# A change to a kernel

A Trainium2 kernel in Tile. Each change is traced through the code before it is run; then its result is given, and at the end why.

## The inputs

From the reference program:

~~~python
D_MODEL = 1024
BATCH = 1
SEQ = 512
DEPTH = 2
GRID_W = 64
CTX_LEN = 256
FOUR_GROUPS = 4
FOUR_GC = D_MODEL // 8
FOUR_WIDTH = FOUR_GROUPS * FOUR_GC
NA_HEADS = 8
NA_HEAD_DIM = D_MODEL // 16
NA_WIDTH = NA_HEADS * NA_HEAD_DIM
NA_WIN_ROWS = 8
NA_WIN_COLS = 16
POOL_SIZES = (2, 4, 8, 16)
POOL_GC = D_MODEL // len(POOL_SIZES)
MLP_HIDDEN = 4 * D_MODEL
N_MOD = 6
RMS_EPS = 1e-6
N_EVEN = (DEPTH + 1) // 2
N_ODD = DEPTH // 2
DEPTH_2 = 1
MEM_LEN = 256
HEAD_DIM = 64
NSA_HEADS = D_MODEL // 128
NSA_KV_HEADS = NSA_HEADS // 4
NSA_GROUP = NSA_HEADS // NSA_KV_HEADS
NSA_WIDTH = NSA_HEADS * HEAD_DIM
NSA_KV_WIDTH = NSA_KV_HEADS * HEAD_DIM
CMP_BLOCK = 32
CMP_STRIDE = 16
CMP_HIDDEN = 2 * HEAD_DIM
SLC_BLOCK = 64
N_SELECT = 8
WINDOW = 256
NSA_QBLOCK = SLC_BLOCK
GLA_HEADS = 4
GLA_DK = 64
GLA_DV = 128
GLA_KEY_WIDTH = GLA_HEADS * GLA_DK
GLA_VAL_WIDTH = GLA_HEADS * GLA_DV
GLA_GATE_RANK = 16
GLA_TAU = 16.0
GLA_CHUNK = 64
XATTN_HEADS = 4
XATTN_HEAD_DIM = 128
def setup_inputs(seed=0):
    out = dict(first_inputs(seed))
    for name, value in second_inputs(seed + 1).items():
        if name != "x":
            out[name + "_2"] = value
    return out
def setup_inputs(seed=0):
    import zlib
    import numpy as np
    out = dict(_drawn_inputs(seed))
    spreads = {}
    factors = {'norm1_g': 5.687,
     'q_norm_g': 8.0,
     'k_norm_g': 8.0,
     'rpb': 8.0,
     'ln_mix_g_2': 7.952,
     'nsa_gate_b_2': 8.0,
     'cmp_pos_k_2': 8.0,
     'cmp_w1_k_2': 6.755,
     'cmp_w2_k_2': 6.883,
     'cmp_pos_v_2': 7.015,
     'gla_b_alpha_2': 4.514,
     'gla_norm_g_2': 8.0,
     'ln_x_g_2': 8.0,
     'ln_mem_g_2': 8.0,
     'ln_ffn_g_2': 20.102,
     'conv_b_2': 26.399,
     'ln_final_g_2': 7.958}
    for name, (base, spread) in spreads.items():
        noise = np.random.default_rng([zlib.crc32(name.encode()), seed]).standard_normal(out[name].shape)
        drawn = base * np.exp(spread * noise) if base else spread * noise
        out[name] = __import__('jax').numpy.asarray(drawn.astype(out[name].dtype))
    for name, factor in factors.items():
        out[name] = (out[name] * factor).astype(out[name].dtype)
    return out
~~~

## The kernel

This version passes the check below. Parts that the changes do not touch are left out, as marked.

~~~python
import numpy as np
import concourse.bass as bass
import concourse.bacc as bacc
import concourse.tile as tile
from concourse import mybir
from concourse.bass_utils import run_bass_kernel_spmd
F32 = mybir.dt.float32
F32R = mybir.dt.float32r
I32 = mybir.dt.int32
AF = mybir.ActivationFunctionType
OP = mybir.AluOpType
AX = mybir.AxisListType
P = 128
T = 512
D = 1024
KT = D // P
EPS = 1e-6
MASKED = -1e30
PAGES = 58
WIDE = 528
WORK = 11
PERM = (np.arange(64)[:, None] + 64 * np.arange(8)[None, :]).reshape(-1)
def _cols(v):
    return np.ascontiguousarray(v.reshape(-1, P).T)
def _chunks(w, width):
    k, n = w.shape
    return np.ascontiguousarray(
        w.reshape(k // P, P, n // width, width).transpose(2, 1, 0, 3)).reshape(n // width, P, -1)
class _Vec:
    def __init__(self):
        self.at, self.n = {}, 0
    def add(self, name, n):
        self.at[name] = (self.n, n)
        self.n += n
VEC = _Vec()
# ... lines 36 to 43 left out
    ident = np.eye(P)
# ... lines 45 to 89 left out
def _layout(x, c, ctx, c_ctx, w_mod, b_mod, norm1_g, norm2_g, w_in_even, w_four, q_norm_g, k_norm_g,
# ... lines 91 to 116 left out
    at = np.cumsum([0, 512, 768, 24, 256, 256, 512, 512, 16, 2048])
    qa, kv, ga, qb, kb, vb, rb, al, mg = [w[:, at[i]:at[i + 1]] for i in range(9)]
    order = [0, 4, 1, 5, 2, 6, 3, 7]
# ... lines 120 to 129 left out
    for s, w1, w2 in (("k", cmp_w1_k_2, cmp_w2_k_2), ("v", cmp_w1_v_2, cmp_w2_v_2)):
# ... lines 131 to 146 left out
    def put(name, m):
        s, n = VEC.at[name]
        vec[:, s:s + n] = m
# ... lines 150 to 160 left out
    put("q_scale", np.concatenate([np.tile(0.125 / slopes[:4], (64, 1)), np.tile(0.125 / slopes[4:], (64, 1))]))
    a["vec"] = vec
    return {n: np.ascontiguousarray(m) for n, m in a.items()}
class Kernel:
    def __init__(self, tc, a, out, stack, dbg=None, stop=None):
        self.tc, self.nc, self.a, self.out, self.dbg = tc, tc.nc, a, out, dbg
        self.count = 0
        pool = lambda n, **k: stack.enter_context(tc.tile_pool(name=n, bufs=1, **k))
        self.const = pool("const")
        self.wpool = pool("weights")
        self.pages = pool("pages")
        self.small = pool("small")
        self.psum = pool("psum", space=bass.MemoryType.PSUM)
        self.dram = pool("dram", space=bass.MemoryType.DRAM)
        self.stop = stop
    def name(self, s):
        self.count += 1
        return f"{s}_{self.count}"
    def page(self, s, dtype=F32):
        return self.pages.tile([P, WIDE], dtype, tag="pg", bufs=PAGES, name=self.name(s))[:, :512]
    def wide(self, s, dtype=F32):
        return self.pages.tile([P, WIDE], dtype, tag="wk", bufs=WORK, name=self.name(s))
    def work(self, s, dtype=F32):
        return self.wide(s, dtype)[:, :512]
    def ps(self, s="mm", bufs=3):
        return self.psum.tile([P, 512], F32, tag=s, bufs=bufs, name=self.name("ps" + s))
    def ps_s(self):
        return self.ps("s", 2)
    def ps_t(self):
        return self.ps("t", 2)
    def ps_v(self):
        return self.ps("v", 1)
    def tiny(self, n, s=None):
        tag, bufs = (s, 1) if s else ("ty", 40)
        return self.small.tile([P, n], F32, tag=tag, bufs=bufs, name=self.name(s or "ty"))
    def v(self, name, i=0, n=1):
        s = VEC.at[name][0] + i
        return self.vec[:, s:s + n]
    def load(self, src, n):
        raw = self.wpool.tile([P, 2048], F32, tag="raw", bufs=3, name=self.name("raw"))
        self.last = self.nc.sync.dma_start(raw[:, :n], src).ins
        return raw
    def fetch(self, dst, src):
        with self.tc.issue_after(self.last):
            self.nc.sync.dma_start(dst, src)
    def split(self, raw, n):
        hi = self.wpool.tile([P, 2048], F32R, tag="hi", bufs=2, name=self.name("whi"))
        lo = self.wpool.tile([P, 2048], F32R, tag="lo", bufs=2, name=self.name("wlo"))
        self.nc.scalar.copy(hi[:, :n], raw[:, :n])
        self.nc.vector.tensor_tensor(lo[:, :n], raw[:, :n], hi[:, :n].bitcast(F32), OP.subtract)
        return hi, lo
    def weights(self, src, k, width):
        n = k * width
        hi, lo = self.split(self.load(src, n), n)
        return tuple(w[:, :n].rearrange("p (k c) -> p k c", k=k) for w in (hi, lo))
    def mm3(self, ps, a, b, first, last):
        mm = self.nc.tensor.matmul
        mm(ps, a[0], b[0], start=first, stop=False)
        mm(ps, a[0], b[1], start=False, stop=False)
        mm(ps, a[1], b[0], start=False, stop=last)
    def dense(self, w, acts, evac, width=256, n0=0, tokens=512, order=None):
        k = len(acts)
        order = order or list(range(k))
        for n in range(width // P):
            ps = self.ps()
            for e, i in enumerate(order):
                cut = lambda x: x[:, i, n * P:(n + 1) * P]
                self.mm3(ps[:, :tokens], (cut(w[0]), cut(w[1])), acts[i], e == 0, e == k - 1)
            evac(n0 + n, ps)
    def hilo(self, src, hi=None, lo=None):
        nc = self.nc
        shape = src.shape
        hi = hi if hi is not None else self.page("hi", F32R)[:, :shape[-1]]
        lo = lo if lo is not None else self.page("lo", F32R)[:, :shape[-1]]
        nc.scalar.copy(hi, src)
        nc.vector.tensor_tensor(lo, src, hi.bitcast(F32), OP.subtract)
        return hi, lo
    def rsqrt(self, ps, n, scale):
        nc = self.nc
        x, y, t = self.tiny(n), self.tiny(n), self.tiny(n)
        nc.vector.tensor_scalar(x, ps, scale, EPS, OP.mult, OP.add)
        nc.vector.tensor_scalar(y.bitcast(I32), x.bitcast(I32), -0.5, 1597463007.0, OP.mult, OP.add)
        for s in (1.0, 0.25, 1.0 / 16):
            nc.vector.tensor_tensor(t, y, y, OP.mult)
            nc.vector.scalar_tensor_tensor(t, t, s, x, OP.mult, OP.mult)
            nc.vector.scalar_tensor_tensor(y, t, -3.0, y, OP.add, OP.mult)
        nc.vector.tensor_scalar(y, y, -0.125, None, OP.mult)
        return y
    def rms_tokens(self, tiles, width=512):
        nc = self.nc
        acc = self.page("acc")[:, :width]
        for i, t in enumerate(tiles):
            if i == 0:
                nc.scalar.square(acc, t)
            else:
                s = self.work("sq")[:, :width]
                nc.scalar.square(s, t)
                nc.vector.tensor_tensor(acc, acc, s, OP.add)
        return acc
    def rstd_tokens(self, acc, tokens):
        ps = self.ps()
        n = tokens // P
        for j in range(n):
            self.nc.tensor.matmul(ps[:, j:j + 1], acc[:, j * P:(j + 1) * P], self.ones, start=True, stop=True)
        return self.rsqrt(ps[:, :n], n, 1.0 / D)
    def spread(self, r, tokens):
        ps = self.ps()
        for j in range(tokens // P):
            self.nc.tensor.matmul(ps[:, j * P:(j + 1) * P], r[:, j:j + 1].to_broadcast([P, P]), self.ident,
                                  start=True, stop=True)
        return ps
    def norm(self, tiles, keep=True):
        r = self.rstd_tokens(self.rms_tokens(tiles), 512)
        ps = self.spread(r, 512)
        if not keep:
            return r, ps
        row = self.page("row")
        self.nc.scalar.copy(row, ps)
        return r, row
    def halves(self, n):
        out = []
        for _ in range(n // 2):
            hi, lo = self.page("hh", F32R), self.page("hl", F32R)
            out += [(hi[:, :256], lo[:, :256]), (hi[:, 256:], lo[:, 256:])]
        return out
    def modulated(self, h, row, gain, shift, dst=None):
        nc = self.nc
        t = self.work("mt")[:, :h.shape[-1]]
        nc.vector.scalar_tensor_tensor(t, h, gain, row, OP.mult, OP.mult)
        hi, lo = dst or (self.page("uh", F32R), self.page("ul", F32R))
        nc.scalar.activation(hi, t, AF.Identity, bias=shift)
        nc.vector.scalar_tensor_tensor(lo, t, shift, hi.bitcast(F32), OP.add, OP.subtract)
        return hi, lo
    def gained(self, h, gain):
        nc = self.nc
        hi, lo = self.page("uh", F32R), self.page("ul", F32R)
        nc.scalar.activation(hi, h, AF.Copy, scale=gain)
        nc.vector.scalar_tensor_tensor(lo, h, gain, hi.bitcast(F32), OP.mult, OP.subtract)
        return hi, lo
    def wide_rsqrt(self, ms, n):
        nc = self.nc
        y, t = self.work("wy")[:, :n], self.work("wt")[:, :n]
        nc.scalar.activation(y, ms, AF.Ln, bias=self.eps)
        nc.scalar.activation(y, y, AF.Exp, scale=-0.5)
        nc.scalar.square(t, y)
        nc.vector.scalar_tensor_tensor(t, ms, EPS, t, OP.add, OP.mult)
        nc.vector.scalar_tensor_tensor(y, t, -3.0, y, OP.add, OP.mult)
        return y
    def setup(self):
        nc = self.nc
        self.vec = self.const.tile([P, VEC.n], F32, name="vec")
        nc.sync.dma_start(self.vec, self.a["vec"])
        self.x = []
        for i in range(KT):
            t = self.page("x")
            nc.sync.dma_start(t, self.a["x"][i])
            self.x.append(t)
        sm = self.const.tile([P, 256], F32, name="ksmall")
        nc.sync.dma_start(sm, self.a["k_small"])
        self.ident, self.block = sm[:, :P], sm[:, P:]
        self.ones = self.const.tile([P, 1], F32, name="ones")
        nc.vector.memset(self.ones, 1.0)
        self.ones_e = self.const.tile([P, P], F32, name="ones_e")
        nc.vector.memset(self.ones_e, 1.0 / P)
        self.eps = self.const.tile([P, 1], F32, name="eps")
        nc.vector.memset(self.eps, EPS)
        self.glamask = self.const.tile([P, P], F32, name="glamask")
        nc.sync.dma_start(self.glamask, self.a["k_gla"][:, :P])
        self.modv = self.const.tile([P, 96], F32, name="modv")
        self.modc = self.const.tile([P, 16], F32, name="modc")
        self.gains = self.const.tile([P, 48], F32, name="gains")
        s = self.const.tile([P, 8, 2], F32, name="silu_c")
        e = self.tiny(16, "e16")
        both = self.v("c", 0, 16)
        nc.scalar.activation(e, both, AF.Exp, scale=-1.0)
        nc.vector.tensor_scalar(e, e, 1.0, None, OP.add)
        nc.vector.reciprocal(e, e)
        nc.vector.tensor_tensor(s.rearrange("p k w -> p w k"), both.rearrange("p (w k) -> p w k", w=2),
                                e.rearrange("p (w k) -> p w k", w=2), OP.mult)
        self.silu = s
    def mod_first(self):
# ... lines 342 to 358 left out
        self.cgain = self.const.tile([P, 8], F32, name="cgain")
# ... lines 360 to 363 left out
    def mod_rest(self, g):
        nc = self.nc
        acc = [self.page("macc"), self.page("macc")]
        for kq in range(4):
            raw = self.load(self.a["w_mod_b"][4 * g + kq], 2048).rearrange("p (k c) -> p k c", k=2)
            for k in range(2):
                s = self.silu[:, 2 * kq + k, 0:1]
                for h in range(2):
                    w = raw[:, k, h * 512:(h + 1) * 512]
                    if kq == 0 and k == 0:
                        nc.vector.tensor_scalar(acc[h], w, s, None, OP.mult)
                    else:
                        nc.vector.scalar_tensor_tensor(acc[h], w, s, acc[h], OP.mult, OP.add)
        line = self.dram.tile([1024], F32, tag="line", bufs=4, name=self.name("line"))
        for h in range(2):
            ps = self.ps()
            nc.tensor.matmul(ps[0:1, :], self.ones, acc[h], start=True, stop=True)
            row = self.work("mrow")
            nc.scalar.copy(row[0:1, :], ps[0:1, :])
            nc.gpsimd.dma_start(line[h * 512:(h + 1) * 512].rearrange("(o c) -> o c", o=1), row[0:1, :])
        got = self.tiny(8)
        nc.gpsimd.dma_start(got, line.rearrange("(t p) -> p t", p=P))
        s = 16 + 8 * g
        nc.vector.tensor_tensor(self.modv[:, s:s + 8], got, self.v("b_mod", s, 8), OP.add)
        l, part = divmod(g + 2, 6)
        if part in (1, 4):
            name, at = ("norm1", 8 * l) if part == 1 else ("norm2", 16 + 8 * l)
            nc.vector.scalar_tensor_tensor(self.gains[:, at:at + 8], self.modv[:, s:s + 8], 1.0,
                                           self.v(name, 8 * l, 8), OP.add, OP.mult)
    def mv(self, l, part, i):
        s = 48 * l + 8 * part + i
        return self.modv[:, s:s + 1]
    def gain(self, which, l, i):
        s = 16 * which + 8 * l + i
        return self.gains[:, s:s + 1]
    def layer0_mixer(self):
# ... lines 400 to 416 left out
        for cc in range(2):
# ... lines 418 to 427 left out
        def keep_f(n, ps):
            f[n] = self.hilo(ps)
        for cc in range(2):
# ... lines 431 to 463 left out
        for i in range(4):
            got = {}
            self.mod_rest(i)
            def head_norm(raw, ps, n, gain, scale, what):
                sq = self.work("hsq")[:, :n]
                nc.scalar.square(sq, ps[:, :n])
                nc.scalar.copy(raw[:, :n], ps[:, :n])
                ms = self.ps()
                nc.tensor.matmul(ms[:, :n], self.block, sq, start=True, stop=True)
                r = self.wide_rsqrt(ms[:, :n], n)
                nc.vector.tensor_scalar(raw[:, :n], raw[:, :n], gain, -0.5 * scale, OP.mult, OP.mult)
                nc.vector.tensor_tensor(raw[:, :n], raw[:, :n], r, OP.mult)
                got[what] = raw
            w = self.weights(self.a["w_in1"][4 + i], KT, 256)
            self.dense(w, uc, lambda n, ps: head_norm(self.page("kc"), ps, 256, self.v("k_g"), 1.0, "c"),
                       width=P, tokens=256)
            self.dense(w, u, lambda n, ps: head_norm(self.page("qk"), ps, 512, self.v("q_g" if n else "k_g"),
                                                     0.125 if n else 1.0, n))
            qh, kh, ch = got[1], got[0], got["c"]
            if i == 0:
                self.dump("q0", [qh]); self.dump("k0", [kh]); self.dump("kc0", [ch[:, :256]])
            pv = self.ps_v()
            for hh in range(2):
                h = 2 * i + hh
                rows = slice(64 * hh, 64 * hh + 64)
                win = self.work("rpb")
                src = self.a["rpb"]
                self.fetch(win[:, :265], bass.AP(tensor=src.tensor, offset=src.offset + 465 * h,
                                                 ap=[[1, 16], [31, 8], [1, 265]]))
                ps = self.ps()
                wv = win[:, :265]
                moving = bass.AP(tensor=wv.tensor, offset=wv.offset, ap=[wv.ap[0], [1, 48], [31, 8]])
                nc.tensor.matmul(ps[:, :384], anti, moving, start=True, stop=True)
                b = [self.page("nb"), self.page("nb")]
                nc.vector.tensor_tensor(b[0][:, :384], ps[:, :384], masks[0][:, :384], OP.add)
# ... lines 499 to 507 left out
        for i in range(KT):
            self.fetch(x[i], self.a["x"][i])
        def evac(n, ps):
            nc.vector.scalar_tensor_tensor(x[n], ps, self.mv(0, 2, n), x[n], OP.mult, OP.add)
        for cc in range(4):
            self.dense(self.weights(self.a["w_out1"][cc], KT, 256), y, evac, n0=2 * cc)
        self.dump("hm0", x)
        return x
    def to_keys(self, p, parts):
        nc = self.nc
        out = []
        for s in range(0, len(parts), 4):
            some = parts[s:s + 4]
            ps = self.ps_t()
            for e, src in enumerate(some):
                n = src.shape[-1]
                nc.tensor.transpose(ps[:n, e * P:(e + 1) * P], src, self.ident)
            sb = self.work("pt")
            n = len(some) * P
            full = [e for e, src in enumerate(some) if src.shape[-1] == P]
            m = len(full) * P
            eng = nc.scalar.copy if (s // 4) % 2 == 0 else nc.vector.tensor_copy
            if m:
                eng(sb[:, :m], ps[:, :m])
            if len(full) < len(some):
                k = some[-1].shape[-1]
                eng(sb[:k, m:m + P], ps[:k, m:m + P])
            out += [sb[:src.shape[-1], e * P:(e + 1) * P] for e, src in enumerate(some)]
        return out
    def na_unit(self, j, h, rows, qh, kh, ch, vals, cvals, bias, k0, n, pv):
        nc = self.nc
        qj = qh[rows, j * P:(j + 1) * P]
        sw, sc = self.ps_s(), self.ps_s()
        w = n * P
        nc.tensor.matmul(sw[:, :w], qj, kh[rows, k0 * P:k0 * P + w], start=True, stop=True)
        nc.tensor.matmul(sc[:, :256], qj, ch[rows, :256], start=True, stop=True)
        pw, pc = self.work("pw"), self.work("pc")
        m = self.tiny(4)
        nc.vector.tensor_tensor_reduce(pw[:, :w], sw[:, :w], bias, 1.0, -3e38, OP.add, OP.max, m[:, 0:1])
        nc.vector.reduce_max(m[:, 1:2], sc[:, :256], AX.X)
        nm, r = self.tiny(1), self.tiny(1)
        nc.vector.tensor_scalar(nm, m[:, 0:1], m[:, 1:2], -1.0, OP.max, OP.mult)
        nc.scalar.activation(pw[:, :w], pw[:, :w], AF.Exp, bias=nm, accum_out=m[:, 2:3])
        nc.scalar.activation(pc[:, :256], sc[:, :256], AF.Exp, bias=nm, accum_out=m[:, 3:4])
        nc.vector.tensor_tensor(r, m[:, 2:3], m[:, 3:4], OP.add)
        nc.vector.reciprocal(r, r)
        nc.vector.tensor_scalar(pw[:, :w], pw[:, :w], r, None, OP.mult)
        nc.vector.tensor_scalar(pc[:, :256], pc[:, :256], r, None, OP.mult)
        parts = [pw[:, e * P:(e + 1) * P] for e in range(n)] + [pc[:, :P], pc[:, P:256]]
        pts = self.to_keys(None, parts)
        vs = [vals[k0 + e] for e in range(n)] + cvals
        for e, (pt, vv) in enumerate(zip(pts, vs)):
            nc.tensor.matmul(pv[rows, j * P:(j + 1) * P], vv[:, h * 64:(h + 1) * 64], pt,
                             start=e == 0, stop=e == len(pts) - 1)
    def mlp(self, l, h, to_natural=False):
        nc = self.nc
        _, row = self.norm(h, keep=False)
        u = [self.modulated(h[i], row, self.gain(1, l, i), self.mv(l, 3, i)) for i in range(KT)]
        out = h
        for g in range(4):
            hid = [None] * 8
            def act(n, ps):
                r, q = self.work("relu"), self.work("rsq")
                nc.scalar.activation(r, ps, AF.Relu)
                nc.vector.tensor_tensor(q, r, r, OP.mult)
                hid[n] = self.hilo(q)
            for cc in range(4):
                self.dense(self.weights(self.a["w_mlp1"][l, 4 * g + cc], KT, 256), u, act, n0=2 * cc)
            last = to_natural and g == 3
            if last:
                out = [None] * KT
            def add(n, ps):
                s = self.mv(l, 5, n)
                if last:
                    out[n] = self.page("hn")
                    dst = out[n].rearrange("p (r c) -> p c r", r=8)
                    grid = lambda t: t.rearrange("p (c r) -> p c r", r=8)
                    nc.vector.scalar_tensor_tensor(dst, grid(ps), s, grid(h[n]), OP.mult, OP.add)
                else:
                    nc.vector.scalar_tensor_tensor(h[n], ps, s, h[n], OP.mult, OP.add)
            for cc in range(4):
                self.dense(self.weights(self.a["w_mlp2"][l, g, cc], KT, 256), hid, add, n0=2 * cc)
        return out
    def layer1_mixer(self, h):
        nc = self.nc
        ip = self.tiny(64, "ip")
        nc.sync.dma_start(ip, self.a["k_pool"])
        ps8 = self.tiny(8, "psg")
        nc.vector.tensor_tensor(ps8, self.v("pool_scale", 0, 8), self.modv[:, 48 + 16:48 + 24], OP.mult)
        _, row = self.norm(h, keep=False)
        pooled = []
        for i in range(KT):
            g = i // 2
            w = (2, 4, 8, 16)[g]
            t = self.work("mt")
            nc.vector.scalar_tensor_tensor(t, h[i], self.gain(0, 1, i), row, OP.mult, OP.mult)
            up = self.wide("up")
            nc.vector.memset(up[:, 0:8], 0.0)
            nc.vector.memset(up[:, 520:528], 0.0)
            nc.scalar.activation(up[:, 8:520], t, AF.Identity, bias=self.mv(1, 0, i))
            u = up[:, 8:520]
            a, m = up, 1
            base, n = 8, 512
            cur = up
            length = 528
            eng = nc.gpsimd if g == 3 else nc.vector
            off = 0
            while m < w:
                nxt = self.wide("sm")
                if m == 1:
                    lo, hi = 1, 528
                    eng.tensor_tensor(nxt[:, 1:528], cur[:, 0:527], cur[:, 1:528], OP.add)
                    first, end = 1, 528
                else:
                    s = m // 2
                    eng.tensor_tensor(nxt[:, first + s:end - s], cur[:, first:end - 2 * s],
                                      cur[:, first + 2 * s:end], OP.add)
                    first, end = first + s, end - s
                cur, m = nxt, 2 * m
            s = cur[:, 8:520]
            po = self.work("po")
            nc.vector.scalar_tensor_tensor(po, s, 1.0 / w, u, OP.mult, OP.subtract)
            k = w // 2
            edge = self.tiny(16, "edge")
            nc.vector.tensor_tensor(edge[:, :k], s[:, :k], ip[:, 16 * g:16 * g + k], OP.mult)
            nc.vector.tensor_tensor(po[:, :k], edge[:, :k], u[:, :k], OP.subtract)
            if k > 1:
                nc.vector.tensor_tensor(edge[:, 8:8 + k], s[:, 512 - k:], ip[:, 16 * g + 8:16 * g + 8 + k], OP.mult)
                nc.vector.tensor_tensor(po[:, 512 - k:], edge[:, 8:8 + k], u[:, 512 - k:], OP.subtract)
            if i in (0, 3, 5, 7):
                self.dump(f"pool{i}", [po])
            pooled.append(self.hilo(po))
        w = self.weights(self.a["w_pool"][0], 8, 256)
        for g in range(4):
            for n in range(2):
                ps = self.ps()
                for k in range(2):
                    cut = lambda t: t[:, 2 * g + k, n * P:(n + 1) * P]
                    self.mm3(ps, (cut(w[0]), cut(w[1])), pooled[2 * g + k], k == 0, k == 1)
                o = 2 * g + n
                nc.vector.scalar_tensor_tensor(h[o], ps, ps8[:, o:o + 1], h[o], OP.mult, OP.add)
        self.dump("hm1", h)
    def memory(self):
        nc = self.nc
        mx = []
        for i in range(4):
            t = self.page("mem")
            self.fetch(t, self.a["mem"][i])
            mx += [t[:, :256], t[:, 256:]]
        acc = self.rms_tokens(mx, 256)
        r = self.rstd_tokens(acc, 256)
        ps = self.spread(r, 256)
        row = self.page("mrow")
        nc.scalar.copy(row[:, :256], ps[:, :256])
        rs = self.tiny(2, "memr")
        nc.vector.tensor_copy(rs, r)
        acts = self.halves(KT)
        for i, (hi, lo) in enumerate(acts):
            g = self.v("ln_mem", i)
            nc.scalar.activation(hi, mx[i], AF.Copy, scale=g)
            nc.vector.scalar_tensor_tensor(lo, mx[i], g, hi.bitcast(F32), OP.mult, OP.subtract)
        self.mem_k = [self.page("memk"), self.page("memk")]
        self.mem_v = [self.page("memv"), self.page("memv")]
        def key(n, ps):
            nc.vector.tensor_tensor(self.mem_k[n // 2][:, (n % 2) * 256:(n % 2) * 256 + 256], ps[:, :256],
                                    row[:, :256], OP.mult)
        for cc in range(2):
            self.dense(self.weights(self.a["w_xkv"][cc], KT, 256), acts, key, n0=2 * cc, tokens=256)
        for cc in range(2):
            w = self.weights(self.a["w_xkv"][2 + cc], KT, 256)
            for j in range(2):
                ps = self.ps()
                for k in range(KT):
                    cut = lambda t: t[:, j * P:(j + 1) * P]
                    self.mm3(ps[:, :256], (cut(acts[k][0]), cut(acts[k][1])), (w[0][:, k], w[1][:, k]),
                             k == 0, k == KT - 1)
                nc.scalar.activation(self.mem_v[j][:, cc * 256:(cc + 1) * 256], ps[:, :256], AF.Copy,
                                     scale=rs[:, j:j + 1])
    def mixer2(self, x):
# ... lines 687 to 689 left out
        kept = self.dram.tile([KT, P, T], F32, name="kept")
# ... lines 691 to 699 left out
        def keep(name):
            def evac(n, ps):
                t = self.page(name)
                nc.vector.tensor_tensor(t, ps, row, OP.mult)
                feats[name, n] = t
            return evac
        def w_in2(i):
            return self.weights(self.a["w_in2"][i], KT, 256)
# ... lines 708 to 723 left out
        def keep_q(n, ps):
            t = self.page("q")
            nc.vector.scalar_tensor_tensor(t, ps, self.v("q_scale", n), row, OP.mult, OP.mult)
            qs.append(t)
        for cc in range(2):
            self.dense(w_in2(2 + cc), xa, keep_q, n0=2 * cc)
        gb = self.tiny(24, "gb")
        src = self.a["gate_b"]
        nc.sync.dma_start(gb, bass.AP(tensor=src.tensor, offset=src.offset, ap=[[0, P], [1, 24]]))
        gates = self.tiny(96, "gates")
        for j in range(4):
            g = gates[:, 24 * j:24 * j + 24]
            nc.vector.tensor_tensor(g, tm[0][j][:, 256:280], gb, OP.add)
        nc.scalar.activation(gates, gates, AF.Tanh, scale=0.5)
        nc.vector.tensor_scalar(gates, gates, 0.5, 0.5, OP.mult, OP.add)
        o_nsa = [self.page("on") for _ in range(4)]
        for j in range(4):
            pv = self.ps_v()
            for i in range(4):
                for kv in range(2):
                    self.nsa_unit(j, i, kv, qs[i], feats, kcmp, vcmp, tm[0], b_slc, b_win, b_cmp, gates, pv)
            for i in range(4):
                nc.scalar.copy(o_nsa[i][:, j * P:(j + 1) * P], pv[:, i * P:(i + 1) * P])
        self.dump("o_nsa", o_nsa)
        o_gla = self.gla(w_in2, xa, row, tm)
# ... lines 749 to 751 left out
        mix = [None] * KT
        for cc in range(4):
            wb = self.weights(self.a["w_branch"][cc], KT, 256)
            for n in range(2):
                o = 2 * cc + n
                ts = []
                def gate(_, ps):
                    t = self.work("gt")
                    nc.vector.tensor_tensor(t, ps, row, OP.mult)
                    nc.scalar.activation(t, t, AF.Tanh, scale=0.5)
                    ts.append(t)
# ... lines 763 to 774 left out
        for i in range(KT):
            self.fetch(x[i], kept[i])
        def evac(n, ps):
            nc.vector.scalar_tensor_tensor(x[n], ps, 0.5, x[n], OP.mult, OP.add)
        for cc in range(4):
            self.dense(self.weights(self.a["w_out2"][cc], KT, 256), mix, evac, n0=2 * cc)
        self.dump("x1", x)
        return x
    def gelu2(self, x, ps, n):
        nc = self.nc
        t = self.work("ge")[:, :n]
        nc.scalar.copy(x, ps)
        nc.scalar.square(t, ps)
        nc.vector.tensor_scalar(t, t, 0.044715, 1.0, OP.mult, OP.add)
        nc.vector.tensor_tensor(t, t, x, OP.mult)
        nc.scalar.activation(t, t, AF.Tanh, scale=0.7978845608028654)
        nc.vector.scalar_tensor_tensor(x, t, 1.0, x, OP.add, OP.mult)
    def compress(self, kc, vc):
        nc = self.nc
        res = []
        for s, src in (("k", kc), ("v", vc)):
            z = [self.page("z"), self.page("z")]
            for hd in range(2):
                rows = slice(hd * 64, hd * 64 + 64)
                nc.gpsimd.dma_start(z[hd][0:64, :496], src[rows, :496])
                nc.gpsimd.dma_start(z[hd][64:128, :496], src[rows, 16:512])
                zv = z[hd][:, :496].rearrange("p (n j) -> p n j", j=16)
                nc.vector.tensor_tensor(zv, zv, self.v("pos_" + s, 0, 16)[:, None, :].to_broadcast([P, 31, 16]),
                                        OP.add)
            w1 = self.load(self.a["cmp_w1" + s], 2048).rearrange("p (j m) -> p j m", j=16)
            w2 = self.work("cw2")
            self.fetch(w2[:, :64], self.a["cmp_w2" + s])
            ps = self.ps()
            for hd in range(2):
                for j in range(16):
                    zv = z[hd][:, :496].rearrange("p (n j) -> p n j", j=16)
                    nc.tensor.matmul(ps[:, hd * 31:hd * 31 + 31], w1[:, j], zv[:, :, j], start=j == 0, stop=j == 15)
            g = self.work("cg")
            self.gelu2(g[:, :62], ps[:, :62], 62)
            ps = self.ps()
            dst = self.small.tile([P, 128], F32, tag="cmp" + s, bufs=1, name=self.name("cmp"))
            for hd in range(2):
                gh = g[:, hd * 31:hd * 31 + 31]
                if s == "k":
                    nc.tensor.matmul(ps[hd * 64:hd * 64 + 64, :31], w2[:, :64], gh, start=True, stop=True)
                else:
                    nc.tensor.matmul(ps[:31, hd * 64:hd * 64 + 64], gh, w2[:, :64], start=True, stop=True)
            if s == "k":
                nc.scalar.activation(dst[:, :31], ps[:, :31], AF.Copy, scale=0.5)
            else:
                nc.scalar.activation(dst[:31, :], ps[:31, :128], AF.Copy, scale=0.5)
            res.append(dst)
        return res
    def nsa_unit(self, j, i, kv, q, feats, kcmp, vcmp, tm, b_slc, b_win, b_cmp, gates, pv):
        nc = self.nc
        h = 4 * kv + i
        slope = 2.0 ** -(h + 1)
        rows = slice(64 * kv, 64 * kv + 64)
        qj = q[rows, j * P:(j + 1) * P]
        ns = (j + 1) * P
        nw = min(3, j + 1)
        k0 = j + 1 - nw
        nw *= P
        s1, s2 = self.ps_s(), self.ps_s()
        nc.tensor.matmul(s1[:, :ns], qj, feats["k", 0][rows, :ns], start=True, stop=True)
        nc.tensor.matmul(s2[:, :nw], qj, feats["k", 1][rows, k0 * P:k0 * P + nw], start=True, stop=True)
        nc.tensor.matmul(s2[:, 384:415], qj, kcmp[rows, :31], start=True, stop=True)
        p1, p2 = self.work("p1"), self.work("p2")
        m, e = self.tiny(3), self.tiny(3)
        parts = ((p1[:, :ns], s1[:, :ns], b_slc[:, 512 - ns:]),
                 (p2[:, :nw], s2[:, :nw], b_win[:, 384 - nw:]),
                 (p2[:, 384:415], s2[:, 384:415], b_cmp[:, 24 - 8 * j:55 - 8 * j]))
        for b, (p, s, bias) in enumerate(parts):
            nc.vector.tensor_tensor_reduce(p, s, bias, slope, -1e20, OP.add, OP.max, m[:, b:b + 1])
        nc.vector.tensor_scalar(m, m, -1.0, None, OP.mult)
        for b, (p, _, _) in enumerate(parts):
            nc.scalar.activation(p, p, AF.Exp, bias=m[:, b:b + 1], accum_out=e[:, b:b + 1])
        nc.vector.tensor_scalar(e, e, 1e-30, None, OP.max)
        nc.vector.reciprocal(e, e)
        gj = gates[:, 24 * j + 3 * h:24 * j + 3 * h + 3]
        c = self.tiny(3)
        nc.vector.tensor_tensor(c[:, 0:2], e[:, 0:2], gj[:, 1:3], OP.mult)
        nc.vector.tensor_tensor(c[:, 2:3], e[:, 2:3], gj[:, 0:1], OP.mult)
        for b, (p, _, _) in enumerate(parts):
            nc.vector.tensor_scalar(p, p, c[:, b:b + 1], None, OP.mult)
        srcs = ([p1[:, k * P:(k + 1) * P] for k in range(j + 1)]
                + [p2[:, k * P:(k + 1) * P] for k in range(nw // P)] + [p2[:, 384:415]])
        vs = ([tm[k][:, kv * 64:kv * 64 + 64] for k in range(j + 1)]
              + [tm[k0 + k][:, P + kv * 64:P + kv * 64 + 64] for k in range(nw // P)]
              + [vcmp[:31, kv * 64:kv * 64 + 64]])
        pts = self.to_keys(None, srcs)
        for e_, (pt, vv) in enumerate(zip(pts, vs)):
            nc.tensor.matmul(pv[rows, i * P:(i + 1) * P], vv, pt, start=e_ == 0, stop=e_ == len(pts) - 1)
    def gla(self, w_in2, xa, row, tm):
        nc = self.nc
        reset = self.page("kg")
        self.fetch(reset, self.a["k_gla"][:, P:])
        w2 = self.work("wa2")
        self.fetch(w2[:16, :256], self.a["w_alpha2"])
        ps = self.ps()
        for j in range(4):
            nc.tensor.transpose(ps[:16, j * P:(j + 1) * P], tm[0][j][:, 280:296], self.ident)
        al = self.page("al")
        nc.scalar.copy(al[:16, :], ps[:16, :])
        return [o for n in range(2) for o in self.gla_pair(n, w_in2, xa, row, tm, reset, w2, al)]
    def gla_pair(self, n, w_in2, xa, row, tm, reset, w2, al):
        nc = self.nc
        def val(m, h, rows=slice(0, P)):
            return tm[0][m][rows, 296:424] if h == 0 else tm[1][m][rows, (h - 1) * P:h * P]
        qk = []
        def keep(_, ps):
            t = self.page("gqk")
            nc.vector.tensor_tensor(t, ps, row, OP.mult)
            qk.append(t)
        self.dense(w_in2(4 + n), xa, keep)
        q, k = qk
        ps = self.ps()
        nc.tensor.matmul(ps, w2[:16, n * P:(n + 1) * P], al[:16, :], start=True, stop=True)
        z, e = self.work("gz"), self.work("ge")
        nc.scalar.activation(z, ps, AF.Identity, bias=self.v("b_alpha", n))
# ... lines 895 to 912 left out
        ps = self.ps()
# ... lines 914 to 929 left out
        def state(c):
            return st[c // 4][:, (c % 4) * P:(c % 4 + 1) * P]
        incs = [self.ps(), self.ps()]
        def inc(c):
            return incs[c % 2][:, (c // 2) * P:(c // 2 + 1) * P]
# ... lines 935 to 945 left out
        def keep_r(_, ps):
            t, th = self.page("r"), self.work("th")
            nc.vector.tensor_tensor(t, ps, row, OP.mult)
            nc.scalar.activation(th, t, AF.Tanh, scale=0.5)
            nc.vector.scalar_tensor_tensor(t, th, 1.0, t, OP.add, OP.mult)
            srs.append(t)
# ... lines 952 to 975 left out
    def cross(self, x):
        nc = self.nc
        xa = [self.gained(x[i], self.v("ln_x", i)) for i in range(KT)]
        _, row = self.norm(x)
        o = []
        def head(h, ps):
            q = self.work("xq")
            nc.vector.scalar_tensor_tensor(q, ps, 128 ** -0.5, row, OP.mult, OP.mult)
            k = self.mem_k[h // 2][:, (h % 2) * 256:(h % 2) * 256 + 256]
            pv = self.ps_v()
            for j in range(4):
                s = self.ps_s()
                nc.tensor.matmul(s[:, :256], q[:, j * P:(j + 1) * P], k, start=True, stop=True)
                m, e = self.tiny(1), self.tiny(1)
                p = self.work("xp")
                nc.vector.reduce_max(m, s[:, :256], AX.X, negate=True)
                nc.scalar.activation(p[:, :256], s[:, :256], AF.Exp, bias=m, accum_out=e)
                nc.vector.reciprocal(e, e)
                nc.vector.tensor_scalar(p[:, :256], p[:, :256], e, None, OP.mult)
                pts = self.to_keys(None, [p[:, :P], p[:, P:256]])
                for t, pt in enumerate(pts):
                    nc.tensor.matmul(pv[:, j * P:(j + 1) * P], self.mem_v[t][:, h * P:(h + 1) * P], pt,
                                     start=t == 0, stop=t == 1)
            o.append(self.hilo(pv))
        for cc in range(2):
            self.dense(self.weights(self.a["w_xq"][cc], KT, 256), xa, head, n0=2 * cc)
        def evac(n, ps):
            nc.vector.tensor_tensor(x[n], ps, x[n], OP.add)
        for cc in range(2):
            self.dense(self.weights(self.a["w_xo"][cc], 4, 512), o, evac, width=512, n0=4 * cc)
        self.dump("x2", x)
    def ffn(self, x):
# ... lines 1008 to 1010 left out
        for g, (first, n) in enumerate(((0, 8), (8, 8), (16, 6))):
            hid = []
            for t in range(first, first + n):
# ... lines 1014 to 1033 left out
                self.dense(self.weights(self.a["w_up"][t], KT, 256), xa, half)
            def evac(o, ps):
                nc.vector.tensor_tensor(x[o], ps, x[o], OP.add)
            for cc in range(4):
                self.dense(self.weights(self.a[f"w_dn{g}"][cc], n, 256), hid, evac, n0=2 * cc)
        self.dump("x3", x)
    def finish(self, x):
        nc = self.nc
        _, row = self.norm(x, keep=False)
        for i in range(KT):
            o = self.work("out")
            nc.vector.scalar_tensor_tensor(o, x[i], self.v("ln_final", i), row, OP.mult, OP.mult)
            nc.sync.dma_start(self.out[i], o)
    def dump(self, name, tiles):
        if self.dbg:
            self.dbg(self, name, tiles)
    def run(self):
        self.setup()
        h = self.layer0_mixer()
        h = self.mlp(0, h, to_natural=True)
        self.dump("h0", h)
        for g in range(4, 10):
            self.mod_rest(g)
        self.layer1_mixer(h)
        self.memory()
        self.mlp(1, h)
        self.dump("h1", h)
        h = self.mixer2(h)
        self.cross(h)
        self.ffn(h)
        self.finish(h)
def build(arrays, dbg=None):
    from contextlib import ExitStack
    nc = bacc.Bacc("TRN2", target_bir_lowering=False, num_devices=1)
    a = {n: nc.dram_tensor("in_" + n, m.shape, mybir.dt.from_np(m.dtype), kind="ExternalInput").ap()
         for n, m in arrays.items()}
    out = nc.dram_tensor("out", (KT, P, T), F32, kind="ExternalOutput").ap()
    with tile.TileContext(nc) as tc:
        with ExitStack() as stack:
            Kernel(tc, a, out, stack, dbg).run()
    return nc
def kernel(**inputs):
    arrays = _layout(**{n: np.asarray(m) for n, m in inputs.items()})
    nc = build(arrays)
    r = run_bass_kernel_spmd(nc, [{"in_" + n: m for n, m in arrays.items()}], core_ids=[0])
    return np.ascontiguousarray(r.results[0]["out"].reshape(D, T).T).reshape(1, T, D)
~~~

## The check

Each version is built for the chip and then run in the instruction-level simulator with its race detector on. The run must end, and the outputs must be finite and agree with the reference within bounds. A version can fail by a data race, a semaphore race, a deadlock, NaN or inf, wrong values, a read of memory that it has not written, or a refusal by the build. The simulator fills memory that was never written with NaN and refuses most reads of bytes that still belong to an earlier tile. Tile gives a tile its slot at its first write; tiles of one tag take their slots in the order in which the code first writes them, while other ready work may be reordered; a deadlock over slots is found when the kernel is built. The race detector takes semaphore waits and drains, with what follows from them, as order. Queue order serves between TensorE's matmuls and transposes, except in the row-tile case below; on another engine it does not order a compute instruction's write after an earlier compute instruction's read, whatever the distance. It also counts as data races, when nothing orders them, two engines on one PSUM bank and 32-partition quadrant, reads included; two matmuls from different row tiles of one tiling mode into one bank and quadrant; and two Pool instructions in which different Q7 cores both read or both write the same 16 partitions, the cores being counted from each operand's start partition. A wait on an engine's compute instruction covers its earlier compute instructions. Most reads of SBUF or PSUM bytes last written under another tensor's name are refused, padding included.

## Change 1, to the kernel above

~~~diff
--- before.py
+++ after.py
@@ -18,6 +18,7 @@
 MASKED = -1e30
 PAGES = 58
 WIDE = 528
+BANKS = {"mm": 2, "s": 4, "t": 1, "v": 1}
 WORK = 11
 PERM = (np.arange(64)[:, None] + 64 * np.arange(8)[None, :]).reshape(-1)
 def _cols(v):
@@ -182,14 +183,8 @@
         return self.pages.tile([P, WIDE], dtype, tag="wk", bufs=WORK, name=self.name(s))
     def work(self, s, dtype=F32):
         return self.wide(s, dtype)[:, :512]
-    def ps(self, s="mm", bufs=3):
-        return self.psum.tile([P, 512], F32, tag=s, bufs=bufs, name=self.name("ps" + s))
-    def ps_s(self):
-        return self.ps("s", 2)
-    def ps_t(self):
-        return self.ps("t", 2)
-    def ps_v(self):
-        return self.ps("v", 1)
+    def ps(self, s="s"):
+        return self.psum.tile([P, 512], F32, tag=s, bufs=BANKS[s], name=self.name("ps" + s))
     def tiny(self, n, s=None):
         tag, bufs = (s, 1) if s else ("ty", 40)
         return self.small.tile([P, n], F32, tag=tag, bufs=bufs, name=self.name(s or "ty"))
@@ -218,15 +213,25 @@
         mm(ps, a[0], b[0], start=first, stop=False)
         mm(ps, a[0], b[1], start=False, stop=False)
         mm(ps, a[1], b[0], start=False, stop=last)
-    def dense(self, w, acts, evac, width=256, n0=0, tokens=512, order=None):
+    def dense(self, w, acts, evac, width=256, n0=0, tokens=512, banks="mm", together=False):
         k = len(acts)
-        order = order or list(range(k))
-        for n in range(width // P):
-            ps = self.ps()
-            for e, i in enumerate(order):
-                cut = lambda x: x[:, i, n * P:(n + 1) * P]
-                self.mm3(ps[:, :tokens], (cut(w[0]), cut(w[1])), acts[i], e == 0, e == k - 1)
-            evac(n0 + n, ps)
+        tiles = range(width // P)
+        ps = {}
+        def step(n, i):
+            if i == 0:
+                ps[n] = self.ps(banks)
+            cut = lambda x: x[:, i, n * P:(n + 1) * P]
+            self.mm3(ps[n][:, :tokens], (cut(w[0]), cut(w[1])), acts[i], i == 0, i == k - 1)
+            if i == k - 1:
+                evac(n0 + n, ps[n])
+        if together:
+            for i in range(k):
+                for n in tiles:
+                    step(n, i)
+        else:
+            for n in tiles:
+                for i in range(k):
+                    step(n, i)
     def hilo(self, src, hi=None, lo=None):
         nc = self.nc
         shape = src.shape
@@ -482,7 +487,7 @@
             qh, kh, ch = got[1], got[0], got["c"]
             if i == 0:
                 self.dump("q0", [qh]); self.dump("k0", [kh]); self.dump("kc0", [ch[:, :256]])
-            pv = self.ps_v()
+            pv = self.ps("v")
             for hh in range(2):
                 h = 2 * i + hh
                 rows = slice(64 * hh, 64 * hh + 64)
@@ -518,7 +523,7 @@
         out = []
         for s in range(0, len(parts), 4):
             some = parts[s:s + 4]
-            ps = self.ps_t()
+            ps = self.ps("t")
             for e, src in enumerate(some):
                 n = src.shape[-1]
                 nc.tensor.transpose(ps[:n, e * P:(e + 1) * P], src, self.ident)
@@ -537,7 +542,7 @@
     def na_unit(self, j, h, rows, qh, kh, ch, vals, cvals, bias, k0, n, pv):
         nc = self.nc
         qj = qh[rows, j * P:(j + 1) * P]
-        sw, sc = self.ps_s(), self.ps_s()
+        sw, sc = self.ps("s"), self.ps("s")
         w = n * P
         nc.tensor.matmul(sw[:, :w], qj, kh[rows, k0 * P:k0 * P + w], start=True, stop=True)
         nc.tensor.matmul(sc[:, :256], qj, ch[rows, :256], start=True, stop=True)
@@ -559,7 +564,7 @@
         for e, (pt, vv) in enumerate(zip(pts, vs)):
             nc.tensor.matmul(pv[rows, j * P:(j + 1) * P], vv[:, h * 64:(h + 1) * 64], pt,
                              start=e == 0, stop=e == len(pts) - 1)
-    def mlp(self, l, h, to_natural=False):
+    def mlp(self, l, h, to_natural=False, between=()):
         nc = self.nc
         _, row = self.norm(h, keep=False)
         u = [self.modulated(h[i], row, self.gain(1, l, i), self.mv(l, 3, i)) for i in range(KT)]
@@ -572,7 +577,10 @@
                 nc.vector.tensor_tensor(q, r, r, OP.mult)
                 hid[n] = self.hilo(q)
             for cc in range(4):
-                self.dense(self.weights(self.a["w_mlp1"][l, 4 * g + cc], KT, 256), u, act, n0=2 * cc)
+                self.dense(self.weights(self.a["w_mlp1"][l, 4 * g + cc], KT, 256), u, act, n0=2 * cc,
+                           banks="s" if cc % 2 else "mm", together=g == 0 and cc == 0)
+                if 4 * g + cc < len(between):
+                    between[4 * g + cc]()
             last = to_natural and g == 3
             if last:
                 out = [None] * KT
@@ -586,7 +594,8 @@
                 else:
                     nc.vector.scalar_tensor_tensor(h[n], ps, s, h[n], OP.mult, OP.add)
             for cc in range(4):
-                self.dense(self.weights(self.a["w_mlp2"][l, g, cc], KT, 256), hid, add, n0=2 * cc)
+                self.dense(self.weights(self.a["w_mlp2"][l, g, cc], KT, 256), hid, add, n0=2 * cc,
+                           banks="s" if cc % 2 else "mm")
         return out
     def layer1_mixer(self, h):
         nc = self.nc
@@ -637,6 +646,7 @@
             if i in (0, 3, 5, 7):
                 self.dump(f"pool{i}", [po])
             pooled.append(self.hilo(po))
+        self.memory()
         w = self.weights(self.a["w_pool"][0], 8, 256)
         for g in range(4):
             for n in range(2):
@@ -738,7 +748,7 @@
         nc.vector.tensor_scalar(gates, gates, 0.5, 0.5, OP.mult, OP.add)
         o_nsa = [self.page("on") for _ in range(4)]
         for j in range(4):
-            pv = self.ps_v()
+            pv = self.ps("v")
             for i in range(4):
                 for kv in range(2):
                     self.nsa_unit(j, i, kv, qs[i], feats, kcmp, vcmp, tm[0], b_slc, b_win, b_cmp, gates, pv)
@@ -780,9 +790,9 @@
             self.dense(self.weights(self.a["w_out2"][cc], KT, 256), mix, evac, n0=2 * cc)
         self.dump("x1", x)
         return x
-    def gelu2(self, x, ps, n):
-        nc = self.nc
-        t = self.work("ge")[:, :n]
+    def gelu2(self, x, ps):
+        nc = self.nc
+        t = self.work("ge")[:ps.shape[0], :ps.shape[1]]
         nc.scalar.copy(x, ps)
         nc.scalar.square(t, ps)
         nc.vector.tensor_scalar(t, t, 0.044715, 1.0, OP.mult, OP.add)
@@ -793,24 +803,25 @@
         nc = self.nc
         res = []
         for s, src in (("k", kc), ("v", vc)):
-            z = [self.page("z"), self.page("z")]
+            z = self.wpool.tile([P, 2048], F32, tag="raw", bufs=3, name=self.name("z"))[:, :992]
             for hd in range(2):
                 rows = slice(hd * 64, hd * 64 + 64)
-                nc.gpsimd.dma_start(z[hd][0:64, :496], src[rows, :496])
-                nc.gpsimd.dma_start(z[hd][64:128, :496], src[rows, 16:512])
-                zv = z[hd][:, :496].rearrange("p (n j) -> p n j", j=16)
-                nc.vector.tensor_tensor(zv, zv, self.v("pos_" + s, 0, 16)[:, None, :].to_broadcast([P, 31, 16]),
-                                        OP.add)
+                nc.gpsimd.dma_start(z[0:64, hd * 496:hd * 496 + 496], src[rows, :496])
+                nc.gpsimd.dma_start(z[64:128, hd * 496:hd * 496 + 496], src[rows, 16:512])
+            z = z.rearrange("p (n j) -> p n j", j=16)
+            nc.vector.tensor_tensor(z, z, self.v("pos_" + s, 0, 16)[:, None, :].to_broadcast([P, 62, 16]), OP.add)
             w1 = self.load(self.a["cmp_w1" + s], 2048).rearrange("p (j m) -> p j m", j=16)
             w2 = self.work("cw2")
             self.fetch(w2[:, :64], self.a["cmp_w2" + s])
             ps = self.ps()
-            for hd in range(2):
-                for j in range(16):
-                    zv = z[hd][:, :496].rearrange("p (n j) -> p n j", j=16)
-                    nc.tensor.matmul(ps[:, hd * 31:hd * 31 + 31], w1[:, j], zv[:, :, j], start=j == 0, stop=j == 15)
+            for j in range(16):
+                nc.tensor.matmul(ps[:62, :P], z[:, :, j], w1[:, j], start=j == 0, stop=j == 15)
             g = self.work("cg")
-            self.gelu2(g[:, :62], ps[:, :62], 62)
+            self.gelu2(g[:62, :P], ps[:62, :P])
+            ps = self.ps()
+            nc.tensor.transpose(ps[:, :62], g[:62, :P], self.ident[:62, :62])
+            g = self.work("cgt")
+            nc.scalar.copy(g[:, :62], ps[:, :62])
             ps = self.ps()
             dst = self.small.tile([P, 128], F32, tag="cmp" + s, bufs=1, name=self.name("cmp"))
             for hd in range(2):
@@ -835,7 +846,7 @@
         nw = min(3, j + 1)
         k0 = j + 1 - nw
         nw *= P
-        s1, s2 = self.ps_s(), self.ps_s()
+        s1, s2 = self.ps("s"), self.ps("s")
         nc.tensor.matmul(s1[:, :ns], qj, feats["k", 0][rows, :ns], start=True, stop=True)
         nc.tensor.matmul(s2[:, :nw], qj, feats["k", 1][rows, k0 * P:k0 * P + nw], start=True, stop=True)
         nc.tensor.matmul(s2[:, 384:415], qj, kcmp[rows, :31], start=True, stop=True)
@@ -982,9 +993,9 @@
             q = self.work("xq")
             nc.vector.scalar_tensor_tensor(q, ps, 128 ** -0.5, row, OP.mult, OP.mult)
             k = self.mem_k[h // 2][:, (h % 2) * 256:(h % 2) * 256 + 256]
-            pv = self.ps_v()
+            pv = self.ps("v")
             for j in range(4):
-                s = self.ps_s()
+                s = self.ps("s")
                 nc.tensor.matmul(s[:, :256], q[:, j * P:(j + 1) * P], k, start=True, stop=True)
                 m, e = self.tiny(1), self.tiny(1)
                 p = self.work("xp")
@@ -1050,12 +1061,9 @@
     def run(self):
         self.setup()
         h = self.layer0_mixer()
-        h = self.mlp(0, h, to_natural=True)
+        h = self.mlp(0, h, True, [lambda g=g: self.mod_rest(g) for g in range(4, 10)])
         self.dump("h0", h)
-        for g in range(4, 10):
-            self.mod_rest(g)
         self.layer1_mixer(h)
-        self.memory()
         self.mlp(1, h)
         self.dump("h1", h)
         h = self.mixer2(h)
~~~

### Trace

1. Hunks in order.
- `BANKS = {"mm": 2, "s": 4, "t": 1, "v": 1}`: bank counts per PSUM tag.
- `ps(self, s="s")`: default tag moves from "mm" to "s"; `ps_s`, `ps_t`, `ps_v` go.
- `dense`: `order` goes; `banks` and `together` come in; tiles sit in a dict `ps`.
- `layer0_mixer`, `to_keys`, `na_unit`, `mixer2`, `nsa_unit`, `cross`: renamed calls, "t" with one buffer.
- `mlp`: alternates "mm" and "s", interleaves one dense, calls `between`.
- `layer1_mixer`: `self.memory()` moves ahead of the `w_pool` loop.
- `gelu2`: shape from `ps`.
- `compress`: one `z` in tag "raw", swapped matmul operands, a transpose, a new work tile "cgt".
- `run`: `mod_rest(4..9)` moves into the first `mlp`.

2. Bank total: 2+4+1+1 = 8, each tile [P, 512] F32 = 2048 bytes, one bank. The Trainium skill's PSUM page gives 8 banks of 2 KiB per partition, so the pool fits exactly. The former total, 3+2+2+1, was also 8.

3. Can the "mm" ring of 2 stall? In the plain order, `step(0, 0)` takes a bank, `step(0, 7)` calls `evac`, then n=1 takes the other. With width 512 in `cross`, n=2 waits for the evacuation of n=0, which was written earlier. In `together`, i=0 takes both banks, n=0 then n=1; trips i=1..6 add to each; at i=7, n=0 finishes and evacuates, then n=1. Two tiles live, two banks. `start` is true at i=0 only, once per bank, so no clear touches the other group. `act` needs pages and work tiles, no "mm" bank. This closes at `for n in tiles` with width 256, that is, two tiles.

4. Does an evacuation need a bank that its own caller holds? `head_norm` holds "mm" and takes `ms = self.ps()` in "s". `head` in `cross` holds "mm" until `q` is written, then takes "v", "s" and "t". Different tags, so neither needs a bank that its own caller holds.

5. "s" ring of 4: `na_unit` and `nsa_unit` hold two; the bias `ps` before them is read before `na_unit` needs slots. `mlp` holds `row` (PSUM, from `norm(keep=False)`) until the last `modulated`, all ahead of the first dense. `layer1_mixer` holds `row` through i=7, whose reader precedes `self.memory()`. In `gla_pair`, `incs` holds two; `keep_r`'s dense uses "mm". The lines of `gla_pair`, `mixer2`, `ffn` and `layer0_mixer` that are left out may hold more or call a removed name; the printed lines do not show it.

6. "t" with one bank: in `to_keys` with 8 parts, group s=0 transposes into it, `eng(sb[:, :m], ps[:, :m])` reads it out, then s=4 needs the bank. The second group waits on a copy that depends only on the first, so the order is acyclic. With the 31-column tail, the second copy reads `ps[:31, m:m+P]`, written by that transpose.

7. `mlp` alternation: cc=0,2 on "mm", cc=1,3 on "s". `between[4*g+cc]` runs after the dense, indices 0..5, reaching g=1, cc=1. Every bank of that dense already has its evacuation written, so `mod_rest`'s single `ps[0:1, :]` waits only for earlier work.

8. Does `mod_rest(4..9)` overwrite something the first MLP reads? It writes `modv[:, 16+8g:]`, columns 48..95. The MLP reads `mv(0, 3, i)`, 24..31, and `mv(0, 5, n)`, 40..47. Gains: g=5 gives divmod(7,6) = (1,1), columns 8..15; g=8 gives (1,4), columns 24..31. The MLP reads `gain(1, 0, i)`, 16..23. Disjoint. `layer1_mixer` reads 48..71 and gains 8..15 later. `lambda g=g` binds each value, and the fourth positional argument is `between`.

9. Pages in the first MLP: h 8, u 16, hid 16, macc 2, so 42 live; at g=1 the old hid pages have all their readers written earlier. At g=3, hn adds 8 to 40, making 48. Limit 58. Raw slots: `mod_rest` loads four tiles in turn, each consumed before the fourth needs a slot.

10. `memory` inside `layer1_mixer`: h 8, pooled 16, mem 4, acc 1, row 1, `halves(8)` 8, mem_k and mem_v 4: 42 pages. `fetch` hangs behind `self.last`, a load already issued in code order. It reads neither h nor pooled, and mem_k exists long before `cross`. No cycle.

11. `compress`, `z`: a raw tile cut to 992 columns. hd=0 writes 0:496 on partitions 0:64 and 64:128; hd=1 writes 496:992 on both. Full cover before the add, whose view is [P, 62, 16] and whose bias broadcasts to the same. Column hd*496 + 16n + j: row block index 31*hd + n, matching the old per-head layout. z and w1 use two of three raw slots.

12. Matmul: stationary `z[:, :, j]` is [128, 62] with step 16, moving `w1[:, j]` is [128, 128], output [62, 128] in one bank. The Trainium skill's TensorE page says the result is `lhsT.T @ rhs`, so this is the transpose of the old product. start at j=0, stop at j=15, one group. Both operands are F32 in SBUF. The chain is right.

13. `gelu2` on [62, 128]: `t` is cut by `ps.shape` to 62 by 128. x and t are written in full before they are read, and each vector instruction takes only SBUF inputs. Then `transpose(ps[:, :62], g[:62, :P], self.ident[:62, :62])`: contraction over 62 partitions, output [128, 62]. Is the cut identity right? The top corner of an identity is an identity, and K=62 matches the input's partitions, so unwritten rows 62..127 of `g` are not read. A new "s" tile receives it, so no earlier group shares that bank while live.

14. `cgt[:, :62]` is written on all 128 partitions by a ScalarE copy. `gh = g[:, hd*31:hd*31+31]` reads 0..61, now in the same [m, (hd n)] layout as before. The "k" and "v" products are unchanged and write what `dst` copies: 128 by 31, and 31 by 128. Work tiles per trip: cw2, cg, ge, cgt, four of 11. Work tiles held across the call by unseen lines of `mixer2` cannot be counted.

15. Weighing: no printed line yields a race, a cycle or a wrong index. The riskiest new access is the 62-row transpose with a cut identity, closed by the 62-partition operands on both sides; next come the two-bank "mm" ring under `together`, closed by step 3. Remaining doubt lies in unprinted lines that may hold several "s" or "mm" banks. The forecast is that the check is met.

Verdict before the run: it passes the check (chance of passing: 85 in 100).

### Result

The version passed the check.

## Why change 1 passed

A near version deadlocked:

~~~text
DeadlockException: Deadlock detected!
Tile psmm_46_231 (needed by I-234, InstMatmult from kernel.py::354) is waiting for a slot of tag 'mm' of pool 'psum' (bufs=2); all of that tag's slots are held by psmm_40_208, psmm_41_211.
Tile raw_52_257 (needed by I-258, InstDMACopy from kernel.py::196) is waiting for a slot of tag 'raw' of pool 'weights' (bufs=3); all of that tag's slots are held by raw_47_232, raw_48_238, raw_51_251.
If the tiles on a line above must be live at the same time, raise bufs= for their tag or give some of them another tag.
  line 1085, in kernel: nc = build(arrays)
  line 1079, in build: with tile.TileContext(nc) as tc:
~~~

From that version to this one:

~~~diff
--- before.py
+++ after.py
@@ -184,5 +184,5 @@
     def work(self, s, dtype=F32):
         return self.wide(s, dtype)[:, :512]
-    def ps(self, s="mm"):
+    def ps(self, s="s"):
         return self.psum.tile([P, 512], F32, tag=s, bufs=BANKS[s], name=self.name("ps" + s))
     def tiny(self, n, s=None):
~~~

The easiest place to break is the split of the banks. `BANKS = {"mm": 2, "s": 4, "t": 1, "v": 1}` leaves "mm" two slots where the old default in `ps` had `bufs=3`. Every bare `self.ps()` takes the default, and `def ps(self, s="s")` sends it to the four-slot ring. `dense` names its own ring, `banks="mm"`, and needs at most two tiles of it at once.

The near version differs only in `s="mm"`. Its message says that psmm_46_231 waited for a slot of "mm" (bufs=2) while psmm_40_208 and psmm_41_211 held both, and that raw_52_257 waited while raw_47_232, raw_48_238 and raw_51_251 held "raw". The two waits likely form one chain: weights already loaded wait for a bank, and the next load waits for the weights. The matmul that waits, at kernel.py::354, lies in `mod_first`, whose lines are left out; the printed lines do not show which code holds the two banks.

The rule comes from the message: a tile waits until a slot of its tag is free, and tiles that must be live together need enough bufs for their tag, or some of them another tag. With "s", a bare caller that fitted in three slots has four. `dense` no longer shares that ring unless it is told to, and the score tiles, two in `na_unit` and `nsa_unit`, take "s" slots too. The printed lines hold no other "s" tile across those units.

On a chip. No chip run of this version is shown, and a pass in the simulator leaves that open.

The trace in hindsight. The forecast was right. Step 3 decided for `dense` and steps 4 and 5 for the callers, but the trace did not ask what the default tag in `ps` protects; step 15 named the "62-row transpose" as the riskiest access, while the near run shows it was the ring of bare `self.ps()` calls.

Step 7 is false in "`mod_rest`'s single `ps[0:1, :]`": the loop over `h` takes two tiles, one per trip. Step 8 is false in "`layer1_mixer` reads 48..71": it reads modv 48..55 and 64..71.

Step 5 rested on left-out lines of `gla_pair`, `mixer2`, `ffn` and `layer0_mixer`, and step 14 on those of `mixer2`. The pass settles both for the build and the simulator.

To carry over. When a change re-divides PSUM slots among tags, list every call that takes the default tag, left-out ones included, and compare the slots it had with the slots it now gets and with whom it shares them.
